# A change to a kernel

A Trainium2 kernel in Tile for eight cores. Each change is traced through the code before it is run; then its result is given, and at the end why.

## The inputs

From the reference program:

~~~python
D_MODEL = 1024
BATCH = 1
SEQ = 1024
DEPTH = 2
N_A_LAYERS = DEPTH // 2
N_B_LAYERS = DEPTH - N_A_LAYERS
MEM_TOKENS = 256
MEM_HEADS = 4
MEM_HEAD_DIM = 64
MEM_WIDTH = MEM_HEADS * MEM_HEAD_DIM
CONV_CH = D_MODEL - MEM_WIDTH
CONV_WIDTH = 31
MIX_WIDTH_A = CONV_CH + MEM_WIDTH
SB_HEADS = 4
SB_HEAD_DIM = 128
SB_WIDTH = SB_HEADS * SB_HEAD_DIM
MIX_WIDTH_B = SB_WIDTH + MEM_WIDTH
Q_BLOCK = 128
N_GROUPS = 4
EXPERTS_PER_GROUP = 4
EXPERT_TOP_K = 2
EXPERT_HIDDEN = D_MODEL // 8
EPS = 1e-6
kernel_name = "yoco_conformer_stickbreak_hmoe"
~~~

The reference program's inputs, by name, type and shape, before any split over the cores:

~~~text
x: bfloat16 [1, 1024, 1024]
mem: bfloat16 [1, 256, 1024]
mem_norm_g: bfloat16 [1024]
mix_norm_g: bfloat16 [2, 1024]
ffn_norm_g: bfloat16 [2, 1024]
w_in_a: bfloat16 [1, 1024, 1792]
conv_w: bfloat16 [1, 31, 768]
conv_ln_g: bfloat16 [1, 768]
conv_ln_b: bfloat16 [1, 768]
w_out_a: bfloat16 [1, 1024, 1024]
w_in_b: bfloat16 [1, 1024, 768]
sb_q_norm_g: bfloat16 [1, 128]
w_out_b: bfloat16 [1, 768, 1024]
kv_norm_g: bfloat16 [1024]
w_kv: bfloat16 [1024, 1024]
sb_k_norm_g: bfloat16 [128]
w_mem_kv: bfloat16 [2, 1024, 512]
mem_q_norm_g: bfloat16 [2, 64]
mem_k_norm_g: bfloat16 [2, 64]
router_g_w: bfloat16 [2, 1024, 4]
router_g_b: bfloat16 [2, 4]
router_e_w: bfloat16 [2, 4, 1024, 4]
router_e_b: bfloat16 [2, 4, 4]
moe_w_in: bfloat16 [2, 4, 4, 1024, 256]
moe_w_down: bfloat16 [2, 4, 4, 128, 1024]
~~~

## The kernel

This version passes the check below. Parts that the changes do not touch are left out, as marked.

~~~python
import numpy as np
import ml_dtypes
from concourse import mybir
import concourse.bass as bass
BF = mybir.dt.bfloat16
F32 = mybir.dt.float32
ACT = mybir.ActivationFunctionType
OP = mybir.AluOpType
AX = mybir.AxisListType
G8 = [list(range(8))]
ALL8 = ("core_a", "core_b", "hbm")
EPS = 1e-6
# ... lines 13 to 20 left out
def _consts():
# ... lines 22 to 37 left out
    c["ioc"] = np.broadcast_to(a(32) - 128.0, (128, 32))
    c["dm0"] = (t[:, None] < a(64)[None, :]).astype(float)
    c["dm1"] = (t[:, None] < 64 + a(64)[None, :]).astype(float)
    off, parts, o = {}, [], 0
    for k, v in c.items():
        off[k] = (o, v.shape[1])
        o += v.shape[1]
        parts.append(v)
    return np.concatenate(parts, 1).astype(ml_dtypes.bfloat16), off
def kernel(tc, ins, outs):
    nc = tc.nc
    V, S, T, P, SP = nc.vector, nc.scalar, nc.tensor, nc.gpsimd, nc.sync
    carr, coff = _consts()
# ... lines 51 to 59 stand in the diff
        SP.dma_start(out=xs[:], in_=ins["x"][0])
        cst = wp.tile([128, carr.shape[1]], BF, name="cst")
        SP.dma_start(out=cst[:], in_=cdram[:, :])
# ... lines 63 to 125 stand in the diff
            red = "reduce" in kw
            with tc.collective(replica_groups=G8, shared_outs=[out], shared_ins=[in_] if red else [], sems=1) as cc:
                inc = cc.remote_dma_broadcast_einops(out, in_, remote_sem=cc.sems[0], **kw)
                cc.wait_inc(cc.sems[0], inc, acquire=[out], acquire_for_writing=[in_] if red else [])
        def rsqrt(out, ss, n, width=1):
            t = small([128, width], name="rsq%d" % width)
            V.tensor_scalar(t[:], ss, 1.0 / n, EPS, OP.mult, OP.add)
            P.tensor_tensor(out, t[:], eps1[:, 0:width], OP.pow)
        def row_rstd(x_ap, n):
            junk = small([128, 1024], BF, name="junk", bufs=1)
            ss = small([128, 1], name="ss")
            S.activation(junk[:, 0:n], x_ap, ACT.Square, accum_out=ss[:])
            r_ = small([128, 1], name="rstd")
            rsqrt(r_[:], ss[:], n)
            return r_
        def transpose8(dst, src, gain=None, n=8, eng=None):
            b = bank(BF)
            for k in range(n):
                T.transpose(b[:, 128 * k:128 * k + 128], src[:, 128 * k:128 * k + 128], C("ident"))
            bv = b[:, 0:128 * n].rearrange("p (k t) -> p k t", k=n)
            if gain is None:
                h = n // 2
                V.tensor_copy(dst[:, 0:h], bv[:, 0:h])
# ... lines 149 to 164 stand in the diff
        V.tensor_copy(gT[:, 0:62], gb[:, 0:62])
        def gain(nm):
            o, n = grow[nm]
            return gT[:, o:o + n]
        def split_gain(hi, lo, w, nm):
            g_ = gain(nm)
            V.tensor_tensor(hi, w[:], g_.unsqueeze(2).to_broadcast([128, 8, hi.shape[2]]), OP.mult)
            for k in range(8):
                V.scalar_tensor_tensor(lo[:, k], w[:, k], g_[:, k:k + 1], hi[:, k], OP.mult, OP.subtract)
        wag = wa[:].rearrange("p k a n -> p k (a n)")
        V.tensor_tensor(wag, wa[:].rearrange("p k a n -> p k (a n)"), gain("mix0").unsqueeze(2).to_broadcast([128, 8, 192]), OP.mult)
        clh = wp.tile([128, 12], F32, name="clh")
        o_, _ = grow["clg"]
        V.tensor_scalar(clh[:], gT[:, o_:o_ + 12], 0.5, None, OP.mult)
        sbg = wp.tile([128, 1], F32, name="sbg")
        V.scalar_tensor_tensor(sbg[:], gain("sbq"), float(128 ** -0.5), gain("sbk"), OP.mult, OP.mult)
        mT = small([128, 2, 8, 128], BF, name="mT", bufs=1, tag="moexT")
# ... lines 182 to 189 left out
        for b in range(2):
            for k in range(8):
                for j in range(2):
                    T.matmul(mb[:, 128 * b:128 * b + 128], lhsT=mT[:, b, k, :], rhs=wmh[:, j, k],
# ... lines 194 to 196 left out
        for b in range(2):
            S.activation(mjk[:], mb[:, 128 * b:128 * b + 64], ACT.Square, scale=rm[:, b:b + 1], accum_out=mss[:, b:b + 1])
# ... lines 199 to 206 left out
        for b in range(2):
            V.scalar_tensor_tensor(mkf[:, b], mb[:, 128 * b:128 * b + 64], mrs[:, b:b + 1], mgp[:], OP.mult, OP.mult)
            split(mkf[:, b], mkv[:, b, 0], mkv[:, b, 1])
            V.tensor_scalar(mvf[:, b], mb[:, 128 * b + 64:128 * b + 128], rm[:, b:b + 1], None, OP.mult)
# ... lines 211 to 222 stand in the diff
            kz = wp.tile([128, 4, 2, 256], BF, name="kz%d" % l, tag="kz")
            vz = wp.tile([128, 4, 2, 2 - l, 128], BF, name="vz%d" % l, tag="vz")
            P.memset(kz[:], 0.0)
            P.memset(vz[:], 0.0)
            for pr in range(2):
                b_ = bank(BF)
                for j in range(2):
                    for b in range(2):
                        kin = small([128, 2, 64], BF, name="kin")
                        P.tensor_copy(kin[:], mall[:, 4 * l + 2 * pr:4 * l + 2 * pr + 2, b, j, :])
                        T.transpose(b_[:, 256 * j + 128 * b:256 * j + 128 * b + 128], kin[:].rearrange("p a n -> p (a n)"), C("ident"))
                for hh in range(2):
                    sl = slice(64 * hh, 64 * hh + 64)
                    V.tensor_copy(kz[sl, 2 * pr + hh], b_[sl, 0:512].rearrange("p (j m) -> p j m", j=2))
# ... lines 237 to 243 stand in the diff
            S.activation(sq[:], qb.rearrange("p (h d) -> p h d", h=4), ACT.Square, scale=rtok)
            ss = small([128, 4], name="mqss")
            V.tensor_reduce(ss[:], sq[:], AX.X, OP.add)
            rq = small([128, 4], name="mqr")
            rsqrt(rq[:], ss[:], 64, 4)
            V.tensor_scalar(rq[:], rq[:], rtok, None, OP.mult)
            tb = bank(BF)
            for j in range(2):
                for pr in range(2):
# ... lines 253 to 258 stand in the diff
                for n, (i, j) in enumerate(((0, 0), (0, 1), (1, 0))):
                    T.matmul(sb[h // 2][:, 256 * (h % 2):256 * (h % 2) + 256], lhsT=qT[:, i, h // 2, :], rhs=kz[:, h, j, :],
# ... lines 261 to 265 left out
            pe = small([128, 4, 256], BF, name="mpe", bufs=1)
            sm = small([128, 4], name="msum")
            for h in range(4):
                S.activation(pe[:, h], sb[h // 2][:, 256 * (h % 2):256 * (h % 2) + 256], ACT.Exp,
                             bias=nb[:, h:h + 1], scale=rq[:, h:h + 1], accum_out=sm[:, h:h + 1])
            rs = small([128, 4], name="mrec")
            V.reciprocal(rs[:], sm[:])
# ... lines 273 to 278 stand in the diff
            for pr in range(2):
                todo = [(2 * pr + hh, b, j) for hh in range(2) for b in range(2) for j in range(2 - l)]
                for i, (h, b, j) in enumerate(todo):
                    T.matmul(ob[:, 128 * pr:128 * pr + 128], lhsT=vz[:, h, b, j, :], rhs=pT[:, 2 * h + b, :],
                             start=(i == 0), stop=(i == len(todo) - 1))
            ov = ob[:, 0:256].rearrange("p (a t) -> p a t", a=2)
            if dlo is None:
# ... lines 286 to 301 stand in the diff
        for g in range(3):
            T.matmul(eb[:, 36 * g:36 * g + 36], lhsT=wbd[:, g].rearrange("p s c -> p (s c)"), rhs=C("E")[0:124, :], start=True, stop=True)
        V.tensor_copy(wr[:], eb[:, 0:108].rearrange("p (g j) -> p g j", g=3))
        for g in range(3):
            V.tensor_tensor(tw[:, g], C("cm").unsqueeze(1).to_broadcast([128, 36, 32]),
# ... lines 307 to 332 stand in the diff
        for i in range(2):
            cb = bank()
            for g in range(3):
                for m in range(9):
                    T.matmul(cb[:, 128 * g:128 * g + 128], lhsT=up[:, g, bass.ds(8 - m + i, 128, 2)],
                             rhs=tw[:, g, 4 * m:4 * m + 4, :].rearrange("p a c -> p (a c)"), start=(m == 0), stop=(m == 8))
            for g in range(3):
# ... lines 340 to 345 stand in the diff
            V.bn_stats(st[:, i], lf[:, 384 * i:384 * i + 384])
        mv = small([128, 2], name="bmv")
# ... lines 348 to 351 left out
        V.tensor_scalar(ln[:], lf, mv[:, 0:1], lr[:], OP.subtract, OP.mult)
        lb = bank(BF)
        for k in range(6):
# ... lines 355 to 366 stand in the diff
            for i in range(2):
                V.tensor_tensor(xout[:, 512 * i:512 * i + 512], bs[i][:], xin[:, 512 * i:512 * i + 512], OP.add)
        x1 = ap.tile([128, 1024], F32, name="x1", tag="x1")
        out_proj([(mixA[:, k, :], k if k < 8 else k - 2) for k in (6, 7, 8, 9, 0, 1, 2, 3, 4, 5)], woa, xs, x1)
        wi1 = wp.tile([128, 2, 8, 256], BF, name="wi1", tag="wqh")
        wd1 = wp.tile([128, 2, 1024], BF, name="wd1", tag="wq")
# ... lines 373 to 397 stand in the diff
            V.tensor_scalar(goh[:], lg[:, 0:4], gm[:], -1.0, OP.is_ge, OP.add)
            me = small([128, 4, 4], name="mel")
            V.scalar_tensor_tensor(me[:], goh[:].unsqueeze(2).to_broadcast([128, 4, 4]), 1e30,
                                   lg[:, 4:20].rearrange("p (g e) -> p g e", g=4), OP.mult, OP.add)
# ... lines 402 to 405 left out
            V.tensor_scalar(m2[:], mef, t8[:, 1:2], None, OP.is_ge)
            pb = bank()
# ... lines 408 to 429 stand in the diff
            eg = small([128, 4], name="eg")
            sg = small([128, 2], name="sg")
            S.activation(eg[:], lg[:, 0:4], ACT.Exp, bias=ngm[:, 0:1], accum_out=sg[:, 0:1])
            ee = small([128, 16], name="ee")
            S.activation(ee[:], mef, ACT.Exp, bias=ngm[:, 1:2])
            em = small([128, 16], name="em")
            V.tensor_tensor(em[:], ee[:], m2[:], OP.mult)
            V.tensor_reduce(sg[:, 1:2], em[:], AX.X, OP.add)
            sp_ = small([128, 1], name="sgp")
            V.scalar_tensor_tensor(sp_[:], sg[:, 0:1], 2.0, sg[:, 1:2], OP.mult, OP.mult)
            ri = small([128, 1], name="sgr")
# ... lines 441 to 492 stand in the diff
                k = 4 * hf + kk
                for j in range(2):
                    T.matmul(tb2[:, 128 * kk:128 * kk + 128], lhsT=x2s[:, j, 128 * k:128 * k + 128], rhs=C("ident"), start=(j == 0), stop=(j == 1))
            for kk in range(4):
                k = 4 * hf + kk
                tk = tb2[:, 128 * kk:128 * kk + 128]
                for dst, nm in ((sT, "kv"), (h2T, "mix1")):
                    S.activation(dst[:, 0, k], tk, ACT.Copy, scale=gain(nm)[:, k:k + 1])
# ... lines 501 to 512 stand in the diff
            S.activation(sq[:], b_[:].rearrange("p (h d) -> p h d", h=4), ACT.Square, scale=r2[:])
            ss = small([128, 4], name="hss")
            V.tensor_reduce(ss[:], sq[:], AX.X, OP.add)
            rq = small([128, 4], name="hrs")
            rsqrt(rq[:], ss[:], 128, 4)
            V.tensor_scalar(rq[:], rq[:], r2[:], None, OP.mult)
            o = small([128, 4, 128], BF, name=nm, bufs=1)
            V.tensor_tensor(o[:], b_[:].rearrange("p (h d) -> p h d", h=4), rq[:].unsqueeze(2).to_broadcast([128, 4, 128]), OP.mult)
            tb_ = bank(BF)
            for h in range(4):
                T.transpose(tb_[:, 128 * h:128 * h + 128], o[:, h], C("ident"))
            return tb_[:, 0:512].rearrange("p (h t) -> p h t", h=4)
        kt = head_norm(kb, "khat")
        for s in range(2):
            (S.copy if s else V.tensor_copy)(snd[:, :, s, 0:128], kt)
        qt = head_norm(qb, "qhat")
        for s in range(2):
            V.tensor_scalar(snd[:, :, s, 128:192], qt[:, :, 64 * s:64 * s + 64], sbg[:], None, OP.mult)
# ... lines 531 to 546 stand in the diff
            for b in mem:
                o = place[b][1]
                n = 64 * (8 - b)
                T.matmul(zb[:, o:o + n], lhsT=rca[:, b, 0:128], rhs=rca[:, b:8, 128:192], start=True, stop=True)
            S.activation(sp[:, bkx, 0:wid[bkx]], zb[:, 0:wid[bkx]], ACT.Softplus)
            S.activation(un[:, bkx, 0:wid[bkx]], zb[:, 0:wid[bkx]], ACT.Softplus, scale=-1.0)
# ... lines 553 to 559 stand in the diff
            for b in mem:
                o = place[b][1]
                n = 64 * (8 - b)
                T.matmul(rvb[:, o:o + n], lhsT=C("ident"), rhs=un[:, bkx, o:o + n], start=True, stop=False)
                for b2 in range(7, b, -1):
                    x_, y_ = place[b2]
                    n2 = 64 * (8 - b2)
                    T.matmul(rvb[:, o + n - n2:o + n], lhsT=C("ones"), rhs=sp[:, x_, y_:y_ + n2], start=False, stop=False)
                T.matmul(rvb[:, o:o + n], lhsT=C("us"), rhs=sp[:, bkx, o:o + n], start=False, stop=True)
            S.activation(wt[:, bkx, 0:wid[bkx]], rvb[:, 0:wid[bkx]], ACT.Exp, scale=-1.0)
            for b in mem:
                o = place[b][1]
                V.tensor_tensor(wt[:, bkx, o:o + 64], wt[:, bkx, o:o + 64], dmk[:], OP.mult)
        for b in range(8):
            x_, y_ = place[b]
            n = 64 * (8 - b)
            T.matmul(atb[:, 512 - n:512], lhsT=rca[:, b, 192:320], rhs=wt[:, x_, y_:y_ + n], start=(b == 0), stop=(b == 7), skip_group_check=True)
        ao = ap.tile([128, 8, 64], BF, name="ao")
        V.tensor_copy(ao[:], atb[:].rearrange("p (r t) -> p r t", r=8))
        art = ap.tile([128, 8, 64], BF, name="art")
        collective(art[:], ao[:], rearrange="R p S f -> S p R f")
        x3 = ap.tile([128, 1024], F32, name="x3", tag="x1")
        out_proj([(mixB[:, k, :], 4 + k) for k in range(2)] + [(art[:, 2 * k:2 * k + 2, :].rearrange("p a t -> p (a t)"), k) for k in range(4)], wob, x2, x3)
# ... lines 583 to 590 stand in the diff
~~~

## The check

Each version is built for the chip and then run in the instruction-level simulator with its race detector on. The run must end, and the outputs must be finite and agree with the reference within bounds. A version can fail by a data race, a semaphore race, a deadlock, NaN or inf, wrong values, a read of memory that it has not written, or a refusal by the build. The simulator fills memory that was never written with NaN and refuses most reads of bytes that still belong to an earlier tile. Tile gives a tile its slot at its first write; tiles of one tag take their slots in the order in which the code first writes them, while other ready work may be reordered; a deadlock over slots is found when the kernel is built.

## Change 1, to the kernel above

~~~diff
--- before.py
+++ after.py
@@ -51,9 +51,11 @@
     cdram = nc.inline_tensor(carr, name="kconsts")
     pid = nc.sync.partition_id()
     with tc.sbuf_pool(name="w", bufs=1) as wp, tc.sbuf_pool(name="a", bufs=1) as ap, \
-            tc.sbuf_pool(name="tmp", bufs=2) as tp, tc.psum_pool(name="ps", bufs=8) as pp:
+            tc.sbuf_pool(name="tmp", bufs=2) as tp, tc.psum_pool(name="ps", bufs=4) as pp:
         def bank(dt=F32, shape=None):
             return pp.tile([128, 512] if dt == F32 else [128, 1024], dt, name="bk", tag="bk")
+        def acc():
+            return pp.tile([128, 512], F32, name="acc", tag="acc")
         def small(shape, dt=F32, name="sm", bufs=2, tag=None):
             return tp.tile(shape, dt, name=name, tag=tag or name, bufs=bufs)
         xs = ap.tile([128, 1024], BF, name="xs")
@@ -63,63 +65,57 @@
         def C(k):
             o, n = coff[k]
             return cst[:, o:o + n]
-        gr = wp.tile([64, 128], BF, name="gr")
-        grow = {}
-        r = 0
-        for nm, src, n in (
-            ("mix0", ins["mix_norm_g"][0], 8), ("mix1", ins["mix_norm_g"][1], 8),
-            ("ffn0", ins["ffn_norm_g"][0], 8), ("ffn1", ins["ffn_norm_g"][1], 8),
-            ("kv", ins["kv_norm_g"], 8), ("memn", ins["mem_norm_g"], 8),
-            ("clg", ins["conv_ln_g"][0], 6), ("clb", ins["conv_ln_b"][0], 6),
-            ("sbq", ins["sb_q_norm_g"][0], 1), ("sbk", ins["sb_k_norm_g"], 1),
-        ):
-            S.dma_start(out=gr[r:r + n, :], in_=src.rearrange("(k p) -> k p", p=128))
-            grow[nm] = (r, n)
-            r += n
-        rb = wp.tile([128, 2, 20], BF, name="rb")
-        for l in range(2):
-            S.dma_start(out=rb[:, l, 0:4], in_=ins["router_g_b"][l:l + 1, :].to_broadcast([128, 4]))
-            S.dma_start(out=rb[:, l, 4:20], in_=ins["router_e_b"][l:l + 1].rearrange("o g e -> o (g e)").to_broadcast([128, 16]))
+        memt = ap.tile([128, 2, 1024], BF, name="memt", tag="t4a")
+        SP.dma_start(out=memt[:], in_=ins["mem"][0].rearrange("(b p) d -> p b d", p=128))
         wbd = wp.tile([124, 3, 4, 32], BF, name="wbd")
         P.memset(wbd[:], 0.0)
-        for s in range(4):
-            S.dma_start(out=wbd[31 * s:31 * s + 31, :, s, :], in_=ins["conv_w"][0].rearrange("j (g c) -> j g c", g=3))
+        gr = wp.tile([64, 128], BF, name="gr")
+        grow = {"mix0": (0, 8), "mix1": (8, 8), "ffn0": (16, 8), "ffn1": (24, 8), "kv": (32, 8), "memn": (40, 8),
+                "clg": (48, 6), "clb": (54, 6), "sbq": (60, 1), "sbk": (61, 1)}
+        for r0, src in ((0, ins["mix_norm_g"].rearrange("l (k p) -> (l k) p", p=128)), (40, ins["mem_norm_g"].rearrange("(k p) -> k p", p=128)),
+                        (16, ins["ffn_norm_g"].rearrange("l (k p) -> (l k) p", p=128)), (32, ins["kv_norm_g"].rearrange("(k p) -> k p", p=128)),
+                        (48, ins["conv_ln_g"][0].rearrange("(k p) -> k p", p=128)), (54, ins["conv_ln_b"][0].rearrange("(k p) -> k p", p=128)),
+                        (60, ins["sb_q_norm_g"][0:1, :]), (61, ins["sb_k_norm_g"].rearrange("(k p) -> k p", p=128))):
+            SP.dma_start(out=gr[r0:r0 + src.shape[0], :], in_=src)
         wa = wp.tile([128, 8, 2, 96], BF, name="wa")
         win = ins["w_in_a"][0].rearrange("(k p) n -> p k n", p=128)
         SP.dma_start(out=wa[:, :, 0, :], in_=win[:, :, bass.ds(pid * 96, 96)])
         SP.dma_start(out=wa[:, :, 1, :], in_=win[:, :, bass.ds(pid * 96 + 768, 96)])
-        memt = ap.tile([128, 2, 1024], BF, name="memt", tag="t4a")
-        SP.dma_start(out=memt[:], in_=ins["mem"][0].rearrange("(b p) d -> p b d", p=128))
         wmk = wp.tile([128, 8, 2, 64], BF, name="wmk")
         lsel, hsel = pid // 4, pid % 4
+        wmkv = ins["w_mem_kv"].rearrange("l (k p) n -> p (l k) n", p=128)
+        for kv in range(2):
+            SP.dma_start(out=wmk[:, :, kv, :], in_=wmkv[:, bass.ds(lsel * 8, 8), bass.ds(hsel * 64 + 256 * kv, 64)])
         mg = wp.tile([128, 2, 64], BF, name="mg")
         for i, nm in enumerate(("mem_q_norm_g", "mem_k_norm_g")):
             SP.dma_start(out=mg[:, i, :], in_=ins[nm][bass.ds(lsel, 1), :].to_broadcast([128, 64]))
-        wmkv = ins["w_mem_kv"].rearrange("l (k p) n -> p (l k) n", p=128)
-        for kv in range(2):
-            SP.dma_start(out=wmk[:, :, kv, :], in_=wmkv[:, bass.ds(lsel * 8, 8), bass.ds(hsel * 64 + 256 * kv, 64)])
-        rw = wp.tile([128, 2, 8, 20], BF, name="rw")
-        for l in range(2):
-            SP.dma_start(out=rw[:, l, :, 0:4], in_=ins["router_g_w"][l].rearrange("(k p) n -> p k n", p=128))
-            for g in range(4):
-                SP.dma_start(out=rw[:, l, :, 4 + 4 * g:8 + 4 * g], in_=ins["router_e_w"][l, g].rearrange("(k p) n -> p k n", p=128))
+        for s in range(4):
+            P.dma_start(out=wbd[31 * s:31 * s + 31, :, s, :], in_=ins["conv_w"][0].rearrange("j (g c) -> j g c", g=3))
         wq0 = wp.tile([128, 8, 256], BF, name="wq0", tag="wq")
         SP.dma_start(out=wq0[:], in_=win[:, :, 1536:1792])
+        rb = wp.tile([128, 2, 20], BF, name="rb")
+        rw = wp.tile([128, 2, 8, 20], BF, name="rw")
+        gfr = [wp.tile([128, 1024], BF, name="gfr0", tag="gfr")]
         woa = wp.tile([128, 8, 1024], BF, name="woa", tag="wo")
-        SP.dma_start(out=woa[:], in_=ins["w_out_a"][0].rearrange("(k p) n -> p k n", p=128))
-        wi, wd = [], []
         wi0 = wp.tile([128, 2, 8, 256], BF, name="wi0")
         wd0 = wp.tile([128, 2, 1024], BF, name="wd0")
+        wkv = wp.tile([128, 8, 1024], BF, name="wkv")
+        wib = wp.tile([128, 8, 768], BF, name="wib")
         wi, wd = [wi0], [wd0]
-        def load_moe(l):
-            for e in range(2):
-                SP.dma_start(out=wi[l][:, e], in_=ins["moe_w_in"][l, 0, e].rearrange("(k p) n -> p k n", p=128))
-            SP.dma_start(out=wd[l][:], in_=ins["moe_w_down"][l, 0].rearrange("e p n -> p e n"))
-        load_moe(0)
-        wkv = wp.tile([128, 8, 1024], BF, name="wkv")
-        SP.dma_start(out=wkv[:], in_=ins["w_kv"].rearrange("(k p) n -> p k n", p=128))
-        wib = wp.tile([128, 8, 768], BF, name="wib")
-        SP.dma_start(out=wib[:], in_=ins["w_in_b"][0].rearrange("(k p) n -> p k n", p=128))
+        def gated(src, *parts):
+            for dst, in_ in parts:
+                c_ = dst
+                while len(c_.shape) > 2:
+                    c_ = c_[:, 0]
+                P.tensor_copy(c_[0:1, 0:1], src)
+            for dst, in_ in parts:
+                SP.dma_start(out=dst, in_=in_)
+        def moe_parts(l):
+            return [(wi[l][:, e], ins["moe_w_in"][l, 0, e].rearrange("(k p) n -> p k n", p=128)) for e in range(2)] + \
+                [(wd[l][:], ins["moe_w_down"][l, 0].rearrange("e p n -> p e n"))]
+        def row_parts(w, src, step):
+            v = src.rearrange("(k p) n -> p k n", p=128)
+            return [(w[:, k:k + step], v[:, k:k + step]) for k in range(0, v.shape[1], step)]
         eps1 = wp.tile([128, 8], F32, name="mhalf")
         P.memset(eps1[:], -0.5)
         def collective(out, in_, **kw):
@@ -149,16 +145,26 @@
                 S.copy(dst[:, h:n], bv[:, h:n])
             else:
                 V.tensor_tensor(dst[:], bv, gain.unsqueeze(2).to_broadcast([128, n, 128]), OP.mult)
+        identf = wp.tile([128, 128], F32, name="identf")
+        V.tensor_copy(identf[:], C("ident"))
         def split(src, hi, lo, eng=V):
             S.copy(hi, src)
             eng.tensor_tensor(lo, src, hi, OP.subtract)
-        hT = ap.tile([128, 8, 128], BF, name="hT0", tag="hT")
-        transpose8(hT, xs)
-        hall = ap.tile([128, 8, 8, 128], BF, name="hall", tag="big16")
-        collective(hall[:], hT[:], repeat="R p k t -> S p R k t")
+        hTx = ap.tile([128, 1026], BF, name="hT0")
+        hT = hTx[:, 0:1024].rearrange("p (k t) -> p k t", k=8)
+        hb_ = bank(BF)
+        for k in range(8):
+            T.transpose(hb_[:, 128 * k:128 * k + 128], xs[:, 128 * k:128 * k + 128], C("ident"))
+        V.tensor_copy(hTx[:, 0:512], hb_[:, 0:512])
+        V.tensor_copy(hTx[:, 512:1024], hb_[:, 512:1024])
         rx = row_rstd(xs[:], 1024)
-        rall = ap.tile([128, 8, 1], F32, name="rall")
-        collective(rall[:], rx[:], repeat="R p f -> S p R f")
+        P.tensor_copy(hTx[:, 1024:1026].bitcast(F32), rx[:])
+        hall = ap.tile([128, 8, 1026], BF, name="hall", tag="big16")
+        hl2 = [hall[:, :, 0:512], hall[:, :, 512:1026]]
+        with tc.collective(replica_groups=G8, shared_outs=hl2, sems=2) as cc:
+            incs = [cc.remote_dma_broadcast_einops(hl2[i], hTx[:, 512 * i:512 + 514 * i], remote_sem=cc.sems[i], repeat="R p f -> S p R f") for i in range(2)]
+            for i in range(2):
+                cc.wait_inc(cc.sems[i], incs[i], acquire=[hl2[i]])
         gT = wp.tile([128, 64], F32, name="gT")
         gb = bank(BF)
         T.transpose(gb[:, 0:62], gr[0:62, :], C("ident")[0:62, 0:62])
@@ -211,12 +217,19 @@
             split(mvf[:, b], mkv[:, b, 2], mkv[:, b, 3])
         mall = ap.tile([128, 8, 2, 4, 64], BF, name="mall", tag="mall")
         collective(mall[:].rearrange("p r b f n -> p r (b f n)"), mkv[:].rearrange("p b f n -> p (b f n)"), repeat="R p f -> S p R f")
-        rwh = wp.tile([128, 2, 8, 2, 20], BF, name="rwh")
+        gated(hall[0:1, 0, 1024:1025], *row_parts(woa, ins["w_out_a"][0], 4))
+        SP.dma_start(out=rb[:, :, 0:4], in_=ins["router_g_b"][:, :].unsqueeze(0).to_broadcast([128, 2, 4]))
         for l in range(2):
-            rf = small([128, 8, 20], name="rf")
-            P.tensor_tensor(rf[:], rw[:, l], gain("ffn%d" % l).unsqueeze(2).to_broadcast([128, 8, 20]), OP.mult)
-            P.tensor_copy(rwh[:, l, :, 0, :], rf[:])
-            P.tensor_tensor(rwh[:, l, :, 1, :], rf[:], rwh[:, l, :, 0, :], OP.subtract)
+            SP.dma_start(out=rb[:, l, 4:20], in_=ins["router_e_b"][l:l + 1].rearrange("o g e -> o (g e)").to_broadcast([128, 16]))
+            if l == 0:
+                SP.dma_start(out=gfr[0][:], in_=ins["ffn_norm_g"][0:1, :].to_broadcast([128, 1024]))
+            SP.dma_start(out=rw[:, l, :, 0:4], in_=ins["router_g_w"][l].rearrange("(k p) n -> p k n", p=128))
+            for g in range(4):
+                SP.dma_start(out=rw[:, l, :, 4 + 4 * g:8 + 4 * g], in_=ins["router_e_w"][l, g].rearrange("(k p) n -> p k n", p=128))
+        gated(mall[0:1, 0, 0, 0, 0:1], *moe_parts(0))
+        rwf = wp.tile([128, 2, 8, 20], F32, name="rwf")
+        for l in range(2):
+            P.tensor_tensor(rwf[:, l], rw[:, l], gain("ffn%d" % l).unsqueeze(2).to_broadcast([128, 8, 20]), OP.mult)
         memk = [None, None]
         memv = [None, None]
         def prep_mem(l):
@@ -237,7 +250,6 @@
                     P.tensor_copy(vz[:, 2 * pr + hh, :, :, 64 * hh:64 * hh + 64], mall[:, 4 * l + 2 * pr + hh, :, 2:4 - l, :])
             memk[l], memv[l] = kz, vz
         def mem_attn(l, qb, rtok, dst, dlo=None):
-            kz, vz = memk[l], memv[l]
             qs = small([128, 2, 256], BF, name="mqs", bufs=1)
             split(qb, qs[:, 0], qs[:, 1])
             sq = small([128, 4, 64], name="msq", bufs=1)
@@ -253,6 +265,8 @@
                     T.transpose(tb[:, 256 * j + 128 * pr:256 * j + 128 * pr + 128], qs[:, j, 128 * pr:128 * pr + 128], C("ident"))
             qT = small([128, 2, 2, 128], BF, name="mqT", bufs=1)
             V.tensor_copy(qT[:], tb[:, 0:512].rearrange("p (j a t) -> p j a t", j=2, a=2))
+            yield
+            kz, vz = memk[l], memv[l]
             sb = [bank(), bank()]
             mx = small([128, 4], name="mmx")
             for h in range(4):
@@ -273,6 +287,7 @@
             pn = small([128, 4, 256], BF, name="mpn", bufs=1)
             for h in range(4):
                 V.tensor_scalar(pn[:, h], pe[:, h], rs[:, h:h + 1], None, OP.mult)
+            yield
             pT = small([128, 8, 128], BF, name="mpT", bufs=1)
             transpose8(pT, pn[:].rearrange("p h m -> p (h m)"))
             ob = bank()
@@ -286,16 +301,16 @@
                 V.tensor_copy(dst, ov)
             else:
                 split(ov, dst, dlo)
+            yield
         wqh = wp.tile([128, 2, 8, 256], BF, name="wqh", tag="wqh")
         split_gain(wqh[:, 0], wqh[:, 1], wq0, "mix0")
         qab = bank()
         for k in range(8):
             for j in range(2):
                 T.matmul(qab[:, 0:256], lhsT=hT[:, k, :], rhs=wqh[:, j, k, :], start=(k == 0 and j == 0), stop=(k == 7 and j == 1))
-        prep_mem(0)
         mixA = ap.tile([128, 10, 128], BF, name="mixA")
-        mem_attn(0, qab[:, 0:256], rx[:], mixA[:, 6:8, :], mixA[:, 8:10, :])
-        prep_mem(1)
+        mem0 = mem_attn(0, qab[:, 0:256], rx[:], mixA[:, 6:8, :], mixA[:, 8:10, :])
+        next(mem0)
         tw = wp.tile([128, 3, 36, 32], BF, name="tw", tag="w8")
         eb = bank()
         wr = small([128, 3, 36], BF, name="wr")
@@ -307,26 +322,35 @@
                             wr[:, g].unsqueeze(2).to_broadcast([128, 36, 32]), OP.mult)
         up = ap.tile([128, 3, 264], BF, name="up")
         P.memset(up[:, :, 0:8], 0.0)
+        rall = small([128, 8], name="rall")
+        V.tensor_copy(rall[:].unsqueeze(2), hall[:, :, 1024:1026].bitcast(F32))
+        rh = small([128, 8], name="rhalf")
+        V.tensor_scalar(rh[:], rall[:], 0.5, None, OP.mult)
+        pmr = small([128, 8, 4], name="pmr", bufs=1)
+        V.tensor_tensor(pmr[:], C("pm").unsqueeze(1).to_broadcast([128, 8, 4]), rall[:].unsqueeze(2).to_broadcast([128, 8, 4]), OP.mult)
+        pbs = [acc() for _ in range(4)]
         ub = [bank(), bank()]
-        rh = small([128, 8], name="rhalf")
-        V.tensor_scalar(rh[:], rall[:].rearrange("p r o -> p (r o)"), 0.5, None, OP.mult)
-        pmr = small([128, 8, 4], name="pmr", bufs=1)
-        V.tensor_tensor(pmr[:], C("pm").unsqueeze(1).to_broadcast([128, 8, 4]), rall[:].to_broadcast([128, 8, 4]), OP.mult)
+        def uproj(s, half):
+            for k in range(4 * half, 4 * half + 4):
+                T.matmul(pbs[s // 2][:, 192 * (s % 2):192 * (s % 2) + 192], lhsT=hall[:, s, 128 * k:128 * k + 128], rhs=wag[:, k, :],
+                         start=(k == 0), stop=(k == 7), skip_group_check=True)
         for s in range(8):
-            pb = bank()
-            for k in range(8):
-                T.matmul(pb[:, 0:192], lhsT=hall[:, s, k, :], rhs=wag[:, k, :], start=(k == 0), stop=(k == 7))
+            uproj(s, 0)
+        prep_mem(0)
+        for s in range(8):
+            uproj(s, 1)
+            pb = pbs[s // 2][:, 192 * (s % 2):192 * (s % 2) + 192]
             th = small([128, 96], BF, name="glut")
             S.activation(th[:], pb[:, 96:192], ACT.Tanh, scale=rh[:, s:s + 1])
             cg = small([128, 3, 1, 32], BF, name="gluc")
             V.scalar_tensor_tensor(cg[:].rearrange("p g o c -> p (g o c)"), th[:], 1.0, pb[:, 0:96], OP.add, OP.mult)
             cmk = small([128, 3, 4, 32], BF, name="glum", bufs=2)
-            for g in range(3):
-                V.tensor_tensor(cmk[:, g], cg[:, g].to_broadcast([128, 4, 32]),
-                                pmr[:, s].unsqueeze(2).to_broadcast([128, 4, 32]), OP.mult)
+            V.tensor_tensor(cmk[:], cg[:].to_broadcast([128, 3, 4, 32]),
+                            pmr[:, s:s + 1].unsqueeze(3).to_broadcast([128, 3, 4, 32]), OP.mult)
             for g in range(3):
                 dst = ub[0][:, 256 * g + 32 * s:256 * g + 32 * s + 32] if g < 2 else ub[1][:, 32 * s:32 * s + 32]
                 T.matmul(dst, lhsT=cmk[:, g].rearrange("p s c -> p (s c)"), rhs=C("sel"), start=True, stop=True)
+        next(mem0)
         S.copy(up[:, 0:2, 8:264], ub[0][:].rearrange("p (g t) -> p g t", g=2))
         V.tensor_copy(up[:, 2, 8:264], ub[1][:, 0:256])
         cv = ap.tile([128, 2, 4, 96], BF, name="cv")
@@ -340,6 +364,9 @@
                 (S.copy if g % 2 else V.tensor_copy)(cv[:, i, :, 32 * g:32 * g + 32], cb[:, 128 * g:128 * g + 128].rearrange("p (a c) -> p a c", a=4))
         lnx = ap.tile([128, 8, 96], BF, name="lnx")
         collective(lnx[:], cv[:].rearrange("q i p c -> q (i p) c"), rearrange="R (S t) a c -> S (t a) R c")
+        next(mem0)
+        prep_mem(1)
+        gated(lnx[0:1, 0, 0:1], *row_parts(wkv, ins["w_kv"], 4))
         lf = lnx[:].rearrange("p r c -> p (r c)")
         st = small([128, 2, 6], name="bst")
         for i in range(2):
@@ -355,12 +382,17 @@
             T.transpose(lb[:, 128 * k:128 * k + 128], ln[:, 128 * k:128 * k + 128], C("ident"))
         lth = small([128, 6, 128], BF, name="lth", bufs=1)
         ly = small([128, 6, 128], BF, name="ly", bufs=1)
-        for k in range(6):
-            S.activation(lth[:, k], lb[:, 128 * k:128 * k + 128], ACT.Tanh, scale=clh[:, k:k + 1], bias=clh[:, 6 + k:7 + k])
-            V.tensor_scalar(ly[:, k], lb[:, 128 * k:128 * k + 128], clh[:, k:k + 1], clh[:, 6 + k:7 + k], OP.mult, OP.add)
-        V.scalar_tensor_tensor(mixA[:, 0:6, :], lth[:], 1.0, ly[:], OP.add, OP.mult)
+        for h in range(2):
+            sl = slice(3 * h, 3 * h + 3)
+            V.tensor_tensor(ly[:, sl], lb[:, 384 * h:384 * h + 384].rearrange("p (k t) -> p k t", k=3),
+                            clh[:, 3 * h:3 * h + 3].unsqueeze(2).to_broadcast([128, 3, 128]), OP.mult)
+            V.tensor_tensor(ly[:, sl], ly[:, sl], clh[:, 6 + 3 * h:9 + 3 * h].unsqueeze(2).to_broadcast([128, 3, 128]), OP.add)
+            S.activation(lth[:, sl], ly[:, sl], ACT.Tanh)
+        for h in range(2):
+            sl = slice(3 * h, 3 * h + 3)
+            V.scalar_tensor_tensor(mixA[:, sl, :], lth[:, sl], 1.0, ly[:, sl], OP.add, OP.mult)
         def out_proj(order, w, xin, xout):
-            bs = [bank(), bank()]
+            bs = [acc(), acc()]
             for n, (lhs, k) in enumerate(order):
                 for i in range(2):
                     T.matmul(bs[i][:], lhsT=lhs, rhs=w[:, k, 512 * i:512 * i + 512], start=(n == 0), stop=(n == len(order) - 1))
@@ -373,25 +405,31 @@
         wi.append(wi1)
         wd.append(wd1)
         wob = wp.tile([128, 6, 1024], BF, name="wob", tag="wo")
-        SP.dma_start(out=wob[:], in_=ins["w_out_b"][0].rearrange("(k p) n -> p k n", p=128))
-        load_moe(1)
         def moe(l, xin, emit):
-            rr = row_rstd(xin[:], 1024)
+            xTf = small([128, 8, 128], F32, name="moexT", bufs=1)
+            ss = small([128, 2], name="moess")
+            for hf in range(2):
+                junk = small([128, 1024], BF, name="junk", bufs=1)
+                S.activation(junk[:, 0:512], xin[:, 512 * hf:512 * hf + 512], ACT.Square, accum_out=ss[:, hf:hf + 1])
+                b = bank()
+                for k in range(4):
+                    T.transpose(b[:, 128 * k:128 * k + 128], xin[:, 512 * hf + 128 * k:512 * hf + 128 * k + 128], identf[:])
+                V.tensor_copy(xTf[:, 4 * hf:4 * hf + 4], b[:].rearrange("p (k t) -> p k t", k=4))
+            st_ = small([128, 1], name="moest")
+            V.tensor_scalar(st_[:], ss[:, 0:1], ss[:, 1:2], 1.0 / 1024, OP.add, OP.mult)
+            V.tensor_scalar(st_[:], st_[:], EPS, None, OP.add)
+            rr = small([128, 1], name="moerr")
+            P.tensor_tensor(rr[:], st_[:], eps1[:, 0:1], OP.pow)
             xn = small([128, 1024], BF, name="moexn", bufs=1)
-            V.tensor_scalar(xn[:], xin[:], rr[:], None, OP.mult)
-            xl = small([128, 1024], BF, name="moexl", bufs=1)
-            V.scalar_tensor_tensor(xl[:], xin[:], rr[:], xn[:], OP.mult, OP.subtract)
-            xT = small([128, 2, 8, 128], BF, name="moexT", bufs=1)
-            transpose8(xT[:, 0], xn)
-            transpose8(xT[:, 1], xl)
             lgb = bank()
-            for j in range(2):
-                for k in range(8):
-                    T.matmul(lgb[:, 0:40], lhsT=xT[:, j, k, :], rhs=rwh[:, l, k].rearrange("p a n -> p (a n)"),
-                             start=(k == 0 and j == 0), stop=(k == 7 and j == 1))
+            for k in range(8):
+                T.matmul(lgb[:, 0:20], lhsT=xTf[:, k, :], rhs=rwf[:, l, k], start=(k == 0), stop=(k == 7))
             lg = small([128, 20], name="lg")
-            V.tensor_tensor(lg[:], lgb[:, 0:20], rb[:, l], OP.add)
-            V.tensor_tensor(lg[:], lg[:], lgb[:, 20:40], OP.add)
+            V.scalar_tensor_tensor(lg[:], lgb[:, 0:20], rr[:], rb[:, l], OP.mult, OP.add)
+            for hf in range(2):
+                xr = small([128, 512], F32, name="moexr", bufs=1)
+                S.activation(xr[:], xin[:, 512 * hf:512 * hf + 512], ACT.Copy, scale=rr[:])
+                P.tensor_tensor(xn[:, 512 * hf:512 * hf + 512], xr[:], gfr[l][:, 512 * hf:512 * hf + 512], OP.mult)
             gm = small([128, 1], name="gmx")
             V.tensor_reduce(gm[:], lg[:, 0:4], AX.X, OP.max)
             goh = small([128, 4], name="goh")
@@ -408,22 +446,29 @@
             T.matmul(pb[:, 0:16], lhsT=C("tl"), rhs=m2[:], start=True, stop=True)
             pos = small([128, 16], BF, name="pos")
             V.scalar_tensor_tensor(pos[:], m2[:], -128.0, pb[:, 0:16], OP.mult, OP.add)
-            sh = small([128, 16, 32], BF, name="shot", bufs=1)
-            V.tensor_tensor(sh[:], C("ioc").unsqueeze(1).to_broadcast([128, 16, 32]),
-                            pos[:].unsqueeze(2).to_broadcast([128, 16, 32]), OP.is_equal)
-            shf = sh[:].rearrange("p e c -> p (e c)")
-            dsp = ap.tile([128, 8, 8, 64], BF, name="dsp", tag="m8a")
-            gn = gain("ffn%d" % l)
-            for k in range(8):
-                db = bank()
-                T.matmul(db[:], lhsT=xn[:, 128 * k:128 * k + 128], rhs=shf, start=True, stop=True)
-                dv = db[:].rearrange("p (r s) -> p r s", r=8)
-                if k % 2:
-                    S.activation(dsp[:, :, k, :], dv, ACT.Copy, scale=gn[:, k:k + 1])
-                else:
-                    V.tensor_scalar(dsp[:, :, k, :], dv, gn[:, k:k + 1], None, OP.mult)
-            rcv = ap.tile([128, 8, 8, 64], BF, name="rcv", tag="m8b")
-            collective(rcv[:].rearrange("p r k s -> p r (k s)"), dsp[:].rearrange("p r k s -> p r (k s)"), rearrange="R p S f -> S p R f")
+            sh = small([128, 2, 8, 32], BF, name="shot", bufs=1)
+            pv = pos[:].rearrange("p (r e) -> p e r", e=2)
+            for e in range(2):
+                V.tensor_tensor(sh[:, e], C("ioc").unsqueeze(1).to_broadcast([128, 8, 32]),
+                                pv[:, e].unsqueeze(2).to_broadcast([128, 8, 32]), OP.is_equal)
+            dsp = [ap.tile([128, 8, 8, 32], BF, name="dsp%d" % e, tag="da%d" % e) for e in range(2)]
+            rcv = [ap.tile([128, 8, 8, 32], BF, name="rcv%d" % e, tag="rc%d" % e) for e in range(2)]
+            rcf = [t[:].rearrange("p r k s -> p r (k s)") for t in rcv]
+            with tc.collective(replica_groups=G8, shared_outs=rcf, sems=2) as cc:
+                incs = []
+                for e in range(2):
+                    for kk in range(4):
+                        db = bank()
+                        for j in range(2):
+                            k = 2 * kk + j
+                            T.matmul(db[:, 256 * j:256 * j + 256], lhsT=xn[:, 128 * k:128 * k + 128], rhs=sh[:, e].rearrange("p r c -> p (r c)"), start=True, stop=True)
+                        dv = db[:].rearrange("p (j r s) -> p r j s", j=2, r=8)
+                        (S.copy if kk % 2 else V.tensor_copy)(dsp[e][:, :, 2 * kk:2 * kk + 2, :], dv)
+                    incs.append(cc.remote_dma_broadcast_einops(rcf[e], dsp[e][:].rearrange("p r k s -> p r (k s)"), remote_sem=cc.sems[e], rearrange="R p S f -> S p R f"))
+                for e in range(2):
+                    cc.wait_inc(cc.sems[e], incs[e], acquire=[rcf[e]])
+            if l == 0:
+                gated(rcv[1][0:1, 0, 0, 0:1], *row_parts(wib, ins["w_in_b"][0], 4))
             ngm = small([128, 2], name="ngm")
             V.tensor_scalar(ngm[:, 0:1], gm[:], -1.0, None, OP.mult)
             V.tensor_scalar(ngm[:, 1:2], t8[:, 0:1], -1.0, None, OP.mult)
@@ -441,52 +486,63 @@
             V.reciprocal(ri[:], sp_[:])
             gt = small([128, 16], BF, name="gates")
             V.tensor_scalar(gt[:], em[:], ri[:], None, OP.mult)
-            wc = small([128, 16, 32], BF, name="wcm", bufs=1)
-            V.tensor_tensor(wc[:], sh[:], gt[:].unsqueeze(2).to_broadcast([128, 16, 32]), OP.mult)
-            wc2 = small([128, 2, 2, 8, 16], BF, name="wcp", bufs=1)
+            wc = small([128, 2, 2, 8, 16], BF, name="wcm", bufs=1)
+            gv = gt[:].rearrange("p (r e) -> p e r", e=2)
             for e in range(2):
                 for i in range(2):
-                    P.tensor_copy(wc2[:, e, i], wc[:].rearrange("p (r e) c -> p r e c", e=2)[:, :, e, 16 * i:16 * i + 16])
+                    V.tensor_tensor(wc[:, e, i], sh[:, e, :, 16 * i:16 * i + 16], gv[:, e].unsqueeze(2).to_broadcast([128, 8, 16]), OP.mult)
             wcT = small([128, 4, 128], BF, name="wcT", bufs=1)
-            transpose8(wcT, wc2[:].rearrange("p e i r c -> p (e i r c)"), n=4)
-            ysb = ap.tile([128, 4, 1024], BF, name="ysb", tag="m8a")
+            transpose8(wcT, wc[:].rearrange("p e i r c -> p (e i r c)"), n=4)
+            ysb = [ap.tile([128, 2, 1024], BF, name="ysb%d" % e, tag="da%d" % e) for e in range(2)]
+            yrc = ap.tile([128, 2, 2, 1024], BF, name="yrc", tag="mall" if l else "big16")
+            if l == 0:
+                yv.append(yrc)
+            with tc.collective(replica_groups=G8, shared_outs=[yrc[:, 0], yrc[:, 1]], sems=2) as cc:
+                incs = []
+                for e in range(2):
+                    hb = [bank(), bank()]
+                    for half in range(2):
+                        for k in range(8):
+                            T.matmul(hb[half][:, 0:256], lhsT=wi[l][:, e, k, 128 * half:128 * half + 128],
+                                     rhs=rcv[e][:, :, k, :], start=(k == 0), stop=(k == 7))
+                    tha = small([128, 256], BF, name="moeth")
+                    S.activation(tha[:], hb[0][:, 0:256], ACT.Tanh, scale=0.5)
+                    t1 = small([128, 256], BF, name="moet1")
+                    V.scalar_tensor_tensor(t1[:], tha[:], 1.0, hb[0][:, 0:256], OP.add, OP.mult)
+                    act = small([128, 2, 8, 16], BF, name="moeact")
+                    for i in range(2):
+                        V.tensor_tensor(act[:, i], t1[:].rearrange("p (r i c) -> p r i c", r=8, i=2)[:, :, i],
+                                        hb[1][:, 0:256].rearrange("p (r i c) -> p r i c", r=8, i=2)[:, :, i], OP.mult)
+                    for i in range(2):
+                        for hf in range(2):
+                            yb = bank()
+                            T.matmul(yb[:], lhsT=act[:, i].rearrange("p r c -> p (r c)"), rhs=wd[l][:, e, 512 * hf:512 * hf + 512], start=True, stop=True)
+                            (V.tensor_copy if hf else S.copy)(ysb[e][:, i, 512 * hf:512 * hf + 512], yb[:])
+                    incs.append(cc.remote_dma_broadcast_einops(yrc[:, e], ysb[e][:], remote_sem=cc.sems[e], rearrange="R (S c) k d -> S (R c) k d"))
+                for e in range(2):
+                    cc.wait_inc(cc.sems[e], incs[e], acquire=[yrc[:, e]])
+            ob = [acc(), acc()]
             for e in range(2):
-                hb = bank()
-                for half in range(2):
-                    for k in range(8):
-                        T.matmul(hb[:, 256 * half:256 * half + 256], lhsT=wi[l][:, e, k, 128 * half:128 * half + 128],
-                                 rhs=rcv[:, :, k, 32 * e:32 * e + 32], start=(k == 0), stop=(k == 7))
-                tha = small([128, 256], BF, name="moeth")
-                S.activation(tha[:], hb[:, 0:256], ACT.Tanh, scale=0.5)
-                t1 = small([128, 256], BF, name="moet1")
-                V.scalar_tensor_tensor(t1[:], tha[:], 1.0, hb[:, 0:256], OP.add, OP.mult)
-                act = small([128, 2, 8, 16], BF, name="moeact")
-                for i in range(2):
-                    V.tensor_tensor(act[:, i], t1[:].rearrange("p (r i c) -> p r i c", r=8, i=2)[:, :, i],
-                                    hb[:, 256:512].rearrange("p (r i c) -> p r i c", r=8, i=2)[:, :, i], OP.mult)
-                for i in range(2):
-                    for hf in range(2):
-                        yb = bank()
-                        T.matmul(yb[:], lhsT=act[:, i].rearrange("p r c -> p (r c)"), rhs=wd[l][:, e, 512 * hf:512 * hf + 512], start=True, stop=True)
-                        (V.tensor_copy if hf else S.copy)(ysb[:, 2 * e + i, 512 * hf:512 * hf + 512], yb[:])
-            yrc = ap.tile([128, 4, 1024], BF, name="yrc", tag="m8b")
-            collective(yrc[:], ysb[:], rearrange="R (S c) k d -> S (R c) k d")
+                for hf in range(2):
+                    for i in range(2):
+                        T.matmul(ob[hf][:], lhsT=wcT[:, 2 * e + i, :], rhs=yrc[:, e, i, 512 * hf:512 * hf + 512], start=(e + i == 0), stop=(e + i == 2))
+            emit(ob)
+        x2 = ap.tile([128, 1024], F32, name="x2", tag="t4a")
+        yv = []
+        def emit0(ob):
             for hf in range(2):
-                ob = bank()
-                for j in range(4):
-                    T.matmul(ob[:], lhsT=wcT[:, j, :], rhs=yrc[:, j, 512 * hf:512 * hf + 512], start=(j == 0), stop=(j == 3))
-                emit(hf, ob)
-        x2 = ap.tile([128, 1024], F32, name="x2", tag="t4a")
-        def emit0(hf, ob):
-            V.tensor_tensor(x2[:, 512 * hf:512 * hf + 512], ob[:], x1[:, 512 * hf:512 * hf + 512], OP.add)
+                V.tensor_tensor(x2[:, 512 * hf:512 * hf + 512], ob[hf][:], x1[:, 512 * hf:512 * hf + 512], OP.add)
         moe(0, x1, emit0)
+        gfr.append(wp.tile([128, 1024], BF, name="gfr1", tag="gfr"))
+        SP.dma_start(out=gfr[1][:], in_=ins["ffn_norm_g"][1:2, :].to_broadcast([128, 1024]))
+        gated(yv[0][0:1, 1, 0, 0:1], *(moe_parts(1) + row_parts(wob, ins["w_out_b"][0], 3)))
         r2 = row_rstd(x2[:], 1024)
         lb16 = ap.tile([128, 3, 2, 1024], BF, name="lb16", tag="big16")
         x2s = lb16[:, 0]
         split(x2[:], x2s[:, 0], x2s[:, 1])
         sT = lb16[:, 1].rearrange("p j (k t) -> p j k t", k=8)
         h2T = lb16[:, 2].rearrange("p j (k t) -> p j k t", k=8)
-        kb, qb, vb, mqb = bank(), bank(), bank(), bank()
+        kb, qb, vb, mqb = acc(), acc(), acc(), acc()
         for hf in range(2):
             tb2 = bank()
             for kk in range(4):
@@ -501,12 +557,19 @@
                     V.scalar_tensor_tensor(dst[:, 1, k], tk, gain(nm)[:, k:k + 1], dst[:, 0, k], OP.mult, OP.subtract)
         for k in range(8):
             for j in range(2):
-                st_, sp_ = (k == 0 and j == 0), (k == 7 and j == 1)
-                T.matmul(kb[:], lhsT=sT[:, j, k, :], rhs=wkv[:, k, 0:512], start=st_, stop=sp_)
-                if j == 0:
-                    T.matmul(vb[:], lhsT=sT[:, j, k, :], rhs=wkv[:, k, 512:1024], start=(k == 0), stop=(k == 7))
-                T.matmul(qb[:], lhsT=h2T[:, j, k, :], rhs=wib[:, k, 0:512], start=st_, stop=sp_)
-                T.matmul(mqb[:, 0:256], lhsT=h2T[:, j, k, :], rhs=wib[:, k, 512:768], start=st_, stop=sp_)
+                T.matmul(mqb[:, 0:256], lhsT=h2T[:, j, k, :], rhs=wib[:, k, 512:768], start=(k == 0 and j == 0), stop=(k == 7 and j == 1))
+        mixB = ap.tile([128, 2, 128], BF, name="mixB")
+        mem1 = mem_attn(1, mqb[:, 0:256], r2[:], mixB[:])
+        next(mem1)
+        for k in range(8):
+            for j in range(2):
+                T.matmul(kb[:], lhsT=sT[:, j, k, :], rhs=wkv[:, k, 0:512], start=(k == 0 and j == 0), stop=(k == 7 and j == 1))
+        next(mem1)
+        for k in range(8):
+            for j in range(2):
+                T.matmul(qb[:], lhsT=h2T[:, j, k, :], rhs=wib[:, k, 0:512], start=(k == 0 and j == 0), stop=(k == 7 and j == 1))
+        for k in range(8):
+            T.matmul(vb[:], lhsT=sT[:, 0, k, :], rhs=wkv[:, k, 512:1024], start=(k == 0), stop=(k == 7))
         snd = ap.tile([128, 4, 2, 320], BF, name="snd", tag="t5")
         def head_norm(b_, nm):
             sq = small([128, 4, 128], name="hsq", bufs=1)
@@ -531,16 +594,17 @@
             S.activation(snd[:, :, s, 192:320], vb[:].rearrange("p (h d) -> p h d", h=4), ACT.Copy, scale=r2[:])
         rca = ap.tile([128, 8, 320], BF, name="rca", tag="mall")
         collective(rca[:], snd[:].rearrange("p h s f -> p (h s) f"), rearrange="R p S f -> S p R f")
-        mixB = ap.tile([128, 2, 128], BF, name="mixB")
-        mem_attn(1, mqb[:, 0:256], r2[:], mixB[:])
+        next(mem1)
+        wsm = small([128, 1], name="wsm")
+        S.activation(wsm[:], gT[:, 0:1], ACT.Softplus)
         dmk = wp.tile([128, 64], BF, name="dmk")
         o0, _ = coff["dm0"]
         SP.dma_start(out=dmk[:], in_=cdram[:, bass.ds((pid % 2) * 64 + o0, 64)])
         place = {0: (0, 0), 1: (1, 0), 2: (2, 0), 3: (3, 0), 5: (3, 320), 4: (4, 0), 6: (4, 256), 7: (4, 384)}
         wid = {0: 512, 1: 448, 2: 384, 3: 512, 4: 448}
         sp = ap.tile([128, 5, 512], BF, name="spl", tag="t5")
-        un = ap.tile([128, 5, 512], BF, name="unl", tag="m8a")
-        wt = ap.tile([128, 5, 512], BF, name="wts", tag="m8b")
+        uw = ap.tile([128, 2, 5, 512], BF, name="unwt", tag="big16")
+        un, wt = uw[:, 0], uw[:, 1]
         for bkx in (4, 3, 2, 1, 0):
             zb = bank()
             mem = [b for b in range(8) if place[b][0] == bkx]
@@ -553,7 +617,7 @@
             for b in mem:
                 o = place[b][1]
                 V.tensor_tensor(sp[:, bkx, o:o + 64], sp[:, bkx, o:o + 64], dmk[:], OP.mult)
-        atb = bank()
+        atb = acc()
         for n_, bkx in enumerate((4, 3, 2, 1, 0)):
             rvb = bank()
             mem = [b for b in range(8) if place[b][0] == bkx]
@@ -583,8 +647,14 @@
         xo = ap.tile([128, 2, 512], BF, name="xo")
         xfb = ap.tile([128, 2, 8, 512], BF, name="xfb", tag="big16")
         o3 = outs[0][0].rearrange("(r p) d -> p r d", p=128)
-        def emit1(hf, ob):
-            V.tensor_tensor(xo[:, hf], ob[:], x3[:, 512 * hf:512 * hf + 512], OP.add)
-            collective(xfb[:, hf], xo[:, hf], repeat="R p f -> S p R f")
-            SP.dma_start(out=o3[:, :, 512 * hf:512 * hf + 512], in_=xfb[:, hf])
+        def emit1(ob):
+            with tc.collective(replica_groups=G8, shared_outs=[xfb[:, 0], xfb[:, 1]], sems=2) as cc:
+                incs = []
+                for hf in range(2):
+                    V.tensor_tensor(xo[:, hf], ob[hf][:], x3[:, 512 * hf:512 * hf + 512], OP.add)
+                    incs.append(cc.remote_dma_broadcast_einops(xfb[:, hf], xo[:, hf], remote_sem=cc.sems[hf], repeat="R p f -> S p R f"))
+                for hf in range(2):
+                    cc.wait_inc(cc.sems[hf], incs[hf], acquire=[xfb[:, hf]])
+            for hf in range(2):
+                SP.dma_start(out=o3[:, :, 512 * hf:512 * hf + 512], in_=xfb[:, hf])
         moe(1, x3, emit1)
~~~

### Trace

1. The diff, hunk by hunk:
- PSUM: `bufs=8` becomes `bufs=4`, with tags "bk" and "acc".
- Loads: gains, biases and weights are reordered; `gated` places a one-element P copy before some DMAs; `gfr` is new.
- `hT0` becomes `hTx` [128, 1026], carrying rstd in its last two bf16 columns; `hall` is sent in two parts with `sems=2`.
- Router: `rwf` and `identf` are fp32; `rwh` goes.
- `mem_attn` becomes a generator; `prep_mem` calls move.
- GLU projection: `pbs`, four acc banks, two sources per bank, two half-K passes.
- Conv norm: `ly` feeds the tanh.
- `moe`: dispatch, expert output and return are split by `e`; tags da0/da1, rc0/rc1; `yrc` takes "big16" or "mall".
- Layer B: matmuls reordered; `uw` on "big16"; `atb` is an acc; `emit1` uses two sems.

2. PSUM space. A [128, 512] F32 tile and a [128, 1024] BF tile are each 2048 bytes per partition, one bank. Two tags of four slots make 8 banks, which is what the Trainium skill gives per partition. It fits.

3. Could the slots deadlock? For acc: `pbs` takes 4, read in the s loop; `out_proj` takes 2; `ob` 2, read by `emit`; then `mqb`, `kb`, `qb`, `vb` are first written in that order, 4, all read before `atb`. For bk: `ub` holds 2 when the second part of `mem0` takes `sb`, 2 more, making 4. The next taker, `cb`, waits for the `sb` readers or the `up` copies, and neither needs `cb`. In an expert trip `hb` holds 2 and the `yb` tiles rotate through the rest. No cycle appears.

4. The split all-gather. For i=0 the source is `hTx[:, 0:512]`; for i=1 it is `hTx[:, 512:1026]`. The destinations are `hall[:, :, 0:512]` and `[:, :, 512:1026]`, with the same widths of 512 and 514. Each has its own semaphore and wait. Columns 1024:1026 are written by `P.tensor_copy(hTx[:, 1024:1026].bitcast(F32), rx[:])`, at byte 2048. In `hall` the row pitch is 2052 bytes, a multiple of 4, so the fp32 view is aligned at each r, as the skill's operand-alignment rule asks. `rall` is written from it before `rh` and `pmr`. Closed.

5. `gated`. For `woa`, `c_` shrinks [128, 4, 1024] to [128, 1024], and one element is written. The DMA to the same bytes follows and overwrites it; Tile orders that pair. Source `hall[0:1, 0, 1024:1025]` is half of an fp32, an arbitrary bf16 pattern. Could it be a NaN? Only if its exponent bits are all ones, and the DMA removes it in any case. This leaves a very small chance of a complaint.

6. Loads. The `gr` rows are 0-15 mix, 16-31 ffn, 32-39 kv, 40-47 memn, 48-53 clg, 54-59 clb, 60 and 61. All 62 are written, as `grow` names them. `wbd` is zeroed on P before its four DMAs. `gfr[1]` is loaded before `moe(1, ...)`; its slot waits for `gfr[0]`'s last reader, in `moe(0, ...)`.

7. The generators. `memk[l]` is read only after the first `yield`; `prep_mem(0)` runs before the second `next(mem0)`, and `prep_mem(1)` after the third, when `kz` and `vz` of layer 0 have had their last reads. For layer 1 both were set long before. Closed.

8. The GLU projection. The lines are:
`T.matmul(pbs[s // 2][:, 192 * (s % 2):192 * (s % 2) + 192], ..., start=(k == 0), stop=(k == 7), skip_group_check=True)`
and the loops run `uproj(s, 0)` for all eight s before any `uproj(s, 1)`. Do the two sources of one bank keep their partial sums?

By hand on `pbs[0]`, all 128 partitions:
- s=0, k=0, start: clears the written bits of the bank, writes columns 0:192, sets their bits. k=1..3 add.
- s=1, k=0, start: the Trainium skill's PSUM page says that `first_mm` clears the bits over the whole 2 KiB bank in the written quadrants, whichever bytes are written. Bits of columns 0:192 become clear; their data stays. Columns 192:384 are written; k=1..3 add.
- Second pass, s=0, k=4, no start: the bits of columns 0:192 are clear, so this matmul overwrites. The sum of k=0..3 is lost. k=5..7 add.
- s=1, k=4..7: bits of 192:384 are still set, since s=0 issued no start in between. These add correctly.

Middle trip: `pbs[1]` with s=2 and 3 behaves the same. Last: `pbs[3]`, s=6 loses k=0..3 and s=7 is right. So s=0, 2, 4, 6 hold only 512 of the 1024 contraction rows.

9. Does something close this? `prep_mem(0)` between the passes writes bk banks, not acc. `skip_group_check=True` only suppresses a check. The same flag on `atb` differs: there `start=(b == 0)` gives one start for the whole bank. The other shared banks (`zb`, `rvb` and `cb` among them) finish one group before the next starts. Reordering does not help: within one `pbs` bank the first-half matmuls stay ahead of the second halves in the queue, and TensorE runs matmuls in program order by the skill. The fault stands.

10. Size of the effect. The bad `pb` feeds both the tanh gate and the value half of the GLU for four of eight sequence shards. These go through the conv and its layer norm into `mixA[:, 0:6]`, that is, 768 of 1024 mixing channels. Conv windows carry the error past shard edges. Numbers stay finite, since partial sums are overwritten by valid partial sums.

11. The MoE. `xTf` is fp32 [128, 8, 128], transposed with the fp32 `identf`; the router matmul has both operands fp32. `rr` multiplies the logits afterwards, and `rwf` holds the gain. `xn` now holds the gain too, so its removal from `dsp` is consistent. `sh` is [e, r, c] with expert 2r+e; `wc` is [e, i, r, c], so `wcT[2e+i]` matches `yrc[:, e, i]`. `start` at e+i=0 and `stop` at 2 fall on the first and last trips of each bank. Closed.

12. Tags and space. "big16" passes from `hall` to `yrc`, `lb16`, `uw` and `xfb`, each after the former's last reader; "mall" passes from `mall` to `rca` to the second `yrc`. Growth is small: mainly `gfr` 2048 bytes, `moexr` 2048 and `identf` 512, with `hall` +32, against `rf`, `moexl` and `wcp` removed.

13. Weighing. No refusal, cycle or race was found. The fault certain on every schedule is step 8: the odd source's `start` clears the even source's bits, and four shards lose half their contraction. No error is raised, so the outputs are expected to be finite and to differ from the reference.

Verdict before the run: it gives wrong values (chance of passing: 4 in 100).

### Result

The version produced NaN or inf.

~~~text
concourse.bass_interp.WorkerFailure: Worker process crashed during simulation: 6 (exit code 1), 7 (exit code 1)
Worker 6 raised bass_rust.NonfiniteError: hT0_152 has 1 nan elements, 0.0015199416342412452%
(The other workers' errors are in this exception's `raised`, and on stderr.)
~~~

## Trying a fix

Workers 6 and 7 crashed; the line giving a count is worker 6's. One NaN in 0.0015199416342412452% means 65792 = 128 * 514 elements: the second source, `hTx[:, 512:1026]`, read as bf16. The change's `P.tensor_copy(hTx[:, 1024:1026].bitcast(F32), rx[:])` stores an fp32 rstd there. Its upper half is a finite bf16, but its low mantissa half can have all eight exponent bits set, and the send reads it as NaN. Step 5 weighed this pattern only at the gate copy from `hall[0:1, 0, 1024:1025]`, one element. The repair must put real bf16 values in both columns. A high and low part keep the width and the single transfer, and clean the gate's source too. Step 8's separate fault, two starts in one bank of `pbs`, is mended as well.

~~~diff
--- before.py
+++ after.py
@@ -159,5 +159,5 @@
         V.tensor_copy(hTx[:, 512:1024], hb_[:, 512:1024])
         rx = row_rstd(xs[:], 1024)
-        P.tensor_copy(hTx[:, 1024:1026].bitcast(F32), rx[:])
+        split(rx[:], hTx[:, 1024:1025], hTx[:, 1025:1026])
         hall = ap.tile([128, 8, 1026], BF, name="hall", tag="big16")
         hl2 = [hall[:, :, 0:512], hall[:, :, 512:1026]]
@@ -324,5 +324,5 @@
         P.memset(up[:, :, 0:8], 0.0)
         rall = small([128, 8], name="rall")
-        V.tensor_copy(rall[:].unsqueeze(2), hall[:, :, 1024:1026].bitcast(F32))
+        V.tensor_tensor(rall[:].unsqueeze(2), hall[:, :, 1024:1025], hall[:, :, 1025:1026], OP.add)
         rh = small([128, 8], name="rhalf")
         V.tensor_scalar(rh[:], rall[:], 0.5, None, OP.mult)
@@ -334,5 +334,5 @@
             for k in range(4 * half, 4 * half + 4):
                 T.matmul(pbs[s // 2][:, 192 * (s % 2):192 * (s % 2) + 192], lhsT=hall[:, s, 128 * k:128 * k + 128], rhs=wag[:, k, :],
-                         start=(k == 0), stop=(k == 7), skip_group_check=True)
+                         start=(k == 0 and s % 2 == 0), stop=(k == 7), skip_group_check=True)
         for s in range(8):
             uproj(s, 0)
~~~

Both sent columns are now finite, and their fp32 sum restores rstd to a relative error of about 2 to the -18, far below the bf16 error of `hall`. Each `pbs` bank has one start, at the even source; the odd source's first matmul finds clear bits and overwrites, and both second passes add. This rests on queue order, as `atb` does. No space or count changes. The remaining risk is a later fault in the much changed MoE or collectives. Chance of passing: 77 in 100.

The patched version passed the check.

The run confirms the patch as a whole; no hunk was tested alone, and the patched version was not run on a chip. For the reported NaN it only quiets the check, since the fp32 bits would do no harm on a chip; the second start in each `pbs` bank is a real fault, and it is removed. The patch keeps the split send and the shared banks, and gives up only rstd bits below the two bf16 parts. "The repair must put real bf16 values in both columns" is too strong: the code before the change sent `rx` in an fp32 broadcast of its own.

## Why change 1 failed

The deciding rule is that bytes are tested for NaN in the dtype of the access, not in the dtype that was stored; the size of the access in the message shows it. For arbitrary low bits the NaN chance is 127/32768 for each row, about 4 over 1,024 rows.

Before the change, rstd went out as fp32 from `rx` into an fp32 `rall`, so no halfword of it was ever read as bf16.

The `start` fault of step 8 is separate and real by the Trainium skill's PSUM page: a start clears the written bits of the whole bank in the quadrants it writes. Before the change each s had a bank tile of its own. The failing run ended before it could judge this, and no run had that fault alone.

On a chip the reported NaN would do no harm, so only the checker objects: the send moves bytes, `rall` reads fp32, no matmul takes columns 1024:1026, and the `gated` copy is overwritten.

The trace in hindsight. Step 4 closed `P.tensor_copy(hTx[:, 1024:1026].bitcast(F32), rx[:])` on widths and alignment alone. It never asked in which dtype the send of `hTx[:, 512 * i:512 + 514 * i]` reads those bytes.

Step 5 met the same bytes at `hall[0:1, 0, 1024:1025]` and called NaN "a very small chance", having counted one element where 128 rows on each of eight cores are sent. The BF dtype of `hTx`, the `bitcast(F32)` and the stated rule that NaN fails were all printed, and the send comes long before any comparison of outputs.

Step 8's reasoning about `pbs` is sound. Step 13 ranked that fault first although the send comes earlier, so its expectation of finite values failed.

To carry over. When a change stores a value in one dtype in a buffer that is also accessed in another, check the dtype of every later access, sends included, and count all rows and cores when estimating whether the bytes read as NaN.
